# A change to a kernel

A Trainium2 kernel in raw Bass. Each change is traced through the code before it is run; then its result is given, and at the end why.

## The inputs

From the reference program:

~~~python
D_MODEL = 1024
BATCH = 1
SEQ = 512
DEPTH = 2
N_EVEN = (DEPTH + 1) // 2
N_ODD = DEPTH // 2
HGRN_HEADS = 4
HGRN_DK = 128
HGRN_DV = 128
HGRN_QK_WIDTH = HGRN_HEADS * HGRN_DK
HGRN_V_WIDTH = HGRN_HEADS * HGRN_DV
HGRN_CHUNK = 32
S5_WIDTH = D_MODEL // 2
S5_GROUP = 16
S5_GROUPS = S5_WIDTH // S5_GROUP
S5_STATE = 64
EVEN_PROJ = 2 * HGRN_QK_WIDTH + 2 * HGRN_V_WIDTH + S5_WIDTH
EVEN_MIX = HGRN_V_WIDTH + S5_WIDTH
GDN_HEADS = 8
GDN_DK = 128
GDN_DV = 128
GDN_QK = GDN_HEADS * GDN_DK
GDN_V = GDN_HEADS * GDN_DV
GDN_CONV = 4
GDN_CHUNK = 64
ODD_PROJ = 2 * GDN_QK + 2 * GDN_V + 2 * GDN_HEADS
PEER_HEADS = 8
PEER_NKEYS = 128
PEER_EXPERTS = PEER_NKEYS * PEER_NKEYS
PEER_DKEY = 256
PEER_DHALF = PEER_DKEY // 2
PEER_TOPK = 16
PEER_BLOCK = 128
RMS_EPS = 1e-6
L2_EPS = 1e-6
kernel_name = 'hybrid_hgrn2_s5_gdn_peer'
~~~

The reference program's inputs, by name, type and shape:

~~~text
x: float32 [1, 512, 1024]
norm_mix_w: float32 [2, 1024]
norm_ffn_w: float32 [2, 1024]
norm_out_w: float32 [1024]
ev_in_w: float32 [1, 1024, 2560]
ev_out_w: float32 [1, 1024, 1024]
hgrn_lb: float32 [2, 512]
hgrn_gn_w: float32 [1, 128]
s5_a_re: float32 [1, 32, 64]
s5_a_im: float32 [1, 32, 64]
s5_log_dt: float32 [1, 32]
s5_b_re: float32 [1, 32, 64, 16]
s5_b_im: float32 [1, 32, 64, 16]
s5_c_re: float32 [1, 32, 16, 64]
s5_c_im: float32 [1, 32, 16, 64]
s5_d: float32 [1, 32, 16]
s5_glu_w: float32 [1, 512, 512]
od_in_w: float32 [1, 1024, 4112]
od_out_w: float32 [1, 1024, 1024]
gdn_conv_w: float32 [1, 4, 3072]
gdn_a_log: float32 [1, 8]
gdn_dt_bias: float32 [1, 8]
gdn_gn_w: float32 [1, 128]
peer_wq: float32 [2, 1024, 2048]
peer_sub_keys: float32 [2, 2, 128, 128]
peer_u: float32 [2, 16384, 1024]
peer_v: float32 [2, 16384, 1024]
~~~

## The kernel

This version passes the check below. Parts that the changes do not touch are left out, as marked.

~~~python
import math
from contextlib import ExitStack
import concourse.bass as bass
from concourse import mybir
F32 = mybir.dt.float32
I32 = mybir.dt.int32
U32 = mybir.dt.uint32
ALU = mybir.AluOpType
ACT = mybir.ActivationFunctionType
AX = mybir.AxisListType
P = 128
D = 1024
T = 512
DC = D // P
# ... lines 15 to 20 left out
PH = 8
NK = 128
# ... lines 23 to 34 left out
HEADS = PH * TT
GT = 2 * P
ROUNDS = 2 * HEADS
ROUTE_SLOT = 11
NSLOT = 4
SMALL = [("norm_w", 5 * DC), ("s5_are", ST), ("s5_aim", ST), ("s5_ldt", ST), ("s5_d", 4),
         ("lb", 8), ("gn", 2), ("conv", 96), ("ab", 16), ("ba_w", DC * 16), ("keys", 4 * NK)]
SMALL_AT = {}
_at = 0
for _n, _w in SMALL:
    SMALL_AT[_n] = (_at, _w)
    _at += _w
NSMALL = _at
ARENA = 42888
class Chain:
    def __init__(self, eng, sem):
        self.eng, self.sem, self.base, self.k = eng, sem, 0, 0
    def link(self, ins):
        self.k += 1
        ins.then_inc(self.sem, 1)
# ... lines 55 to 61 stand in the diff
    return head_in_at(1, hd) + 5 if g else (-139, -132, -112, -100)[hd]
def state_at(g, st):
    return 6 + 7 * st if g else 4 * st - 134
def proj_at(g, x):
    if x[0] != "u":
        return head_in_at(g, x[0]) + 3 * x[1]
    return 1 + 3 * x[1] if g else (-170, -155, -128, -123)[x[1]]
PROJ = [("u", i) for i in range(4)] + [(hd, j) for hd in range(HG) for j in range(4)]
PROJ_N = {(g, x): 20 * g + n for g in range(2) for n, x in enumerate(sorted(PROJ, key=lambda x: proj_at(g, x)))}
def mixed_at(g):
    return state_at(g, ST) + 2
def first_at(m):
    return 16 * (17, 33)[m]
# ... lines 75 to 81 stand in the diff
    return back_at(m, p - 1) + 7 if p else first_at(m) + 11 + 6 * m
def z_at(m, c):
    if m == 0:
        return back_at(0, 3) + (14 + 1.5 * c if c < 3 else 35 + 1.5 * (c - 3))
    return first_at(1) + 11 + (1.5 * c if c < 4 else 9 + 2.5 * (c - 4))
def z_banks(m):
    return (0, 1, 2, 3) if m else (0, 1, 0, 1)
def gated(n):
    return n if n <= 4 else n + 4
def front_step(p):
    return 3 if p else 2.5
def out_at(gi):
    return (0, 126, z_at(0, DC) + 2, back_at(1, 3) + 34)[gi]
LONG_FROM = 46 * TOPK
def slot_of(at):
    return at % NS if at < LONG_FROM else (at - LONG_FROM) % NS_LONG
SLOT_BEFORE, SLOT_USE = {}, {}
_uses = {}
# ... lines 100 to 104 left out
def rows_at(t, i):
    return TOPK * PH * t + (-1, -0.5, 0.5, 1)[i]
def out_step(gi):
    return (0, 2.5, 2, 2)[gi]
def out_slot(gi):
    return spread(("even", 0, 1)[gi - 1])
def g_slot(g):
    return spread("even") if g else None
def weight_order():
    todo = []
    for g in range(2):
        for x in PROJ:
            at = x[1] if x[0] == "u" else (8, 4, 12, 16)[x[1]] + x[0]
            todo.append((spread("even")(proj_at(g, x)) if g else proj_at(g, x), 1, "e_mm", PROJ_N[g, x], at))
    for gi in range(4):
        for q in range(PH):
            for c in range(2):
                todo.append((query_at(gi, q) + 1.5 * c, 0, "q_mm", (PH * gi + q) * 2 + c,
                             (28, 84)[gi // 2] + 2 * q + c))
        if gi:
            for c in range(8):
                todo.append((out_slot(gi)(out_at(gi) + out_step(gi) * c), 1, "o_mm", 8 * (gi - 1) + c, (20, 76)[gi // 2] + c))
    for m in range(2):
        for p in range(4):
            for i in range(6):
                todo.append((spread(m)(front_at(m, p) + front_step(p) * i), 1, "m_mm", (4 * m + p) * 6 + i,
                             44 + 8 * (i // 2) + 2 * p + i % 2))
    todo.sort()
    return todo
WROUND = [int(x[0] // TOPK) for x in weight_order()]
# ... lines 135 to 143 stand in the diff
                todo += [(query_at(gi, q) + 1.5, "q", gi, q), (query_at(gi, q) + 4.5, "sc", gi, q)]
    for t in range(1, 2 * TT):
        todo += [(rows_at(t, i), "x", t, i) for i in range(4)]
    for t in range(2 * TT):
        todo += [(TOPK * (PH * t + 8) + (2, 3, 4.5)[i], "hy", t, i) for i in range(3)]
    todo.sort()
    return [x[1:] for x in todo]
SIDE = {x: n for n, x in enumerate(side_order())}
SIDE_MM = {}
_n = 0
for _x in SIDE:
    _n += _x[0] != "q"
    SIDE_MM[_x] = _n
def states_before(n):
    return 2 * min(n, 4) + max(n - 4, 0)
class Paced:
    def __init__(self, start, steps, slot=None):
        self.start, self.steps, self.slot = start, steps, slot or (lambda t: t)
        self.due = self.slot(start)
    def upto(self, now):
        while self.due <= now:
            step = next(self.steps, None)
            self.due = math.inf if step is None else self.slot(self.start + step)
def trunk(nc, xT, wall, glu_w, s5_b, s5_bt, s5_c, small, uv_tab, out):
    ctx = ExitStack()
    with ctx:
# ... lines 170 to 174 left out
        wring = sb("wring", [P, NSLOT, DC, P])
# ... lines 176 to 208 left out
        keys = small_in("keys").rearrange("p (l c k) -> p l c k", l=2, c=2)
# ... lines 210 to 237 left out
        def head_buf(g, hd, i, n=GT):
# ... lines 239 to 271 left out
        sc = region(0, 2 * PH, 2 * NK)
# ... lines 273 to 275 left out
        xn = region(7168, DC, GT)
        pq = region(9216, 2, GT)
# ... lines 278 to 316 left out
        def tl(j):
            return slice(P * j, P * j + P)
# ... lines 319 to 339 left out
        s = {n: sem(n) for n in (
# ... lines 341 to 345 left out
            "g_sq", "g_sum", "g_root", "mix1_ready", "out_added", "hsq_ready", "hsum", "h_root", "xn_ready",
            "first_w", "first_mm", "xn_first", "q_first",
            "q_mm", "m_mm", "o_mm", "side_mm", "side_done", "na_ready",
# ... lines 349 to 360 left out
        w_arrived = [sem(f"w_arrived{i}") for i in range(NSLOT)]
# ... lines 362 to 365 left out
        def _(sp):
            sp.dma_start(consts[:, :], small).then_inc(s["small_loaded"], 16)
            sp.dma_start(h[:, :, own_tokens(0)], xT[:, :, own_tokens(0)]).then_inc(x_loaded[0], 16)
            def load(n):
                if n >= NSLOT:
                    before = WEIGHTS[n - NSLOT]
                    sp.wait_ge(s[before[0]], before[1] + 1)
                sp.dma_start(wring[:, n % NSLOT, :, :], wall[WEIGHTS[n][2]]).then_inc(w_arrived[n % NSLOT], 16)
            for n in range(NSLOT):
# ... lines 375 to 382 left out
            for n in range(NSLOT, len(WEIGHTS)):
# ... lines 384 to 395 left out
            for r in range(ROUNDS + 1):
# ... lines 397 to 410 left out
                for n in range(NSLOT, len(WEIGHTS)):
                    if WROUND[n] == r:
                        load(n)
                t = (r - 9) // PH
                if r >= 41 and (r - 9) % PH == 0:
# ... lines 416 to 419 left out
        def _(pool):
# ... lines 421 to 437 left out
            def gather(g, k):
# ... lines 439 to 443 left out
                if at == LONG_FROM:
                    pool.wait_ge(s["xn_ready"], 4)
# ... lines 446 to 451 left out
            for r in range(ROUNDS):
                if r == 14:
                    row = zT[:, 0, 0:P].bitcast(I32)
                    col = zT[:, 0, P:2 * P].bitcast(I32)
                    pool.wait_ge(s["xn_ready"], 2)
# ... lines 457 to 461 left out
        def _(pe):
# ... lines 463 to 475 left out
            def weights(stream, count, half, o, rhs, first=True):
                n = WSLOT[stream, count]
                if half == 0:
                    pe.wait_ge(w_arrived[n % NSLOT], 16 * (n // NSLOT + 1))
                for k in range(4 * half, 4 * half + 4):
                    mm = pe.matmul(o, wring[:, n % NSLOT, k, :], rhs[k], start=(first and k == 0),
# ... lines 482 to 484 left out
            side = ps[7]
            def side_free(key):
                if SIDE[key]:
                    pe.wait_ge(s["side_done"], SIDE[key])
            def query(gi, q, c):
                if c == 0:
                    side_free(("q", gi, q))
                    pe.wait_ge(s["xn_ready"], gi + 1)
                for half in range(2):
                    weights("q_mm", (PH * gi + q) * 2 + c, half, side[:, GT * c:GT * c + GT],
                            [xn[:, k, :] for k in range(DC)])
            def scores(gi, q):
                side_free(("sc", gi, q))
                for j in range(4):
                    mm = pe.matmul(side[:, tl(j)], pq[:, j % 2, tl(j // 2)], keys[:, gi // 2, j % 2, :],
                                   start=(j == 0), stop=(j == 3), skip_group_check=True)
                mm.then_inc(s["side_mm"], 1)
            def to_rows(t, i):
                side_free(("x", t, i))
                if t == 0:
                    pe.wait_ge(s["xn_first"], 1)
                else:
                    pe.wait_ge(s["xn_ready"], t // 2 + 1)
                at = P * (t % 2) + 64 * (i // 2)
                for k in range(4):
                    for e in range(2):
                        mm = pe.matmul(side[64 * e:64 * e + 64, tl(k)], xn[:, 4 * (i % 2) + k, at:at + 64], ident[:, :],
                                       start=True, stop=True, skip_group_check=True)
                mm.then_inc(s["side_mm"], 1)
# ... lines 514 to 519 left out
            def swap_gates(g):
                pe.wait_ge(s["gate_found"], 2 * g + 1)
                if g:
                    pe.wait_ge(s["gate_found"], 2 * g)
                pe.matmul(ps[6][:, 8:16], swap, gate_hi, start=True, stop=True,
                          skip_group_check=True).then_inc(s["gate_mm"], 1)
            def values(g, b):
                at = g * TOPK + 2 * b
                pe.wait_ge(s["w_ready"], 8 * g + b + 1)
                if b == 0 and g and g % PH == 0:
                    pe.wait_ge(s["y_copied"], g // PH)
                for half in range(2):
                    for j in range(2):
                        mm = pe.matmul(ps[4 + half][64 * j:64 * j + 64, :], wdiag[:, b % PAIRS, j, :],
                                       pair_row(at + j, 1)[:, T * half:T * half + T],
                                       start=(g % PH == 0 and b == 0), stop=False, skip_group_check=True)
                        if half:
                            mm.then_inc(s["v_free"], 1)
            def finish(t, i):
                side_free(("hy", t, i))
                if i == 0:
                    pe.wait_ge(s["y_copied"], t + 1)
                if i < 2:
                    for k in range(4 * i, 4 * i + 4):
                        pe.matmul(side[:, tl(k % 4)], ycur[:, tl(k)], ident[:, :], start=(k % 4 == 0), stop=False,
                                  skip_group_check=True)
                        mm = pe.matmul(side[:, tl(k % 4)], ident[:, :], h[:, k, tl(t % TT)], start=False,
                                       stop=(k % 4 == 3), skip_group_check=True)
                else:
                    for k in range(DC):
                        mm = pe.matmul(side[:, 0:P], mean_d[:, :], ysq[:, k, :], start=(k == 0), stop=(k == DC - 1))
                mm.then_inc(s["side_mm"], 1)
# ... lines 552 to 694 left out
                yield 16
                pe.wait_ge(s["hg_sq"], n + 1)
                pe.matmul(b1[:, 0:GT], mean_h[:, :], head_cum(g, hd), start=True, stop=True).then_inc(s["hg_sum"], 1)
            def first_rows(t, half, chunks):
                banks = ((ps[0], ps[1]), (ps[2], ps[4]))[t]
                for c in chunks:
                    if half == 0:
                        pe.wait_ge(s["first_w"], 16 * (4 if c < 4 else DC))
                    for k in range(4 * half, 4 * half + 4):
                        mm = pe.matmul(banks[c // 4][:, tl(c % 4)], first_w[c][:, k, :], mix[0][k][:, tl(t)],
                                       start=(c % 4 == 0 and k == 0), stop=(k == DC - 1), skip_group_check=True)
                    if half and c % 4 == 3:
                        mm.then_inc(s["first_mm"], 1)
            def first_sum(t):
                for k in range(DC):
                    if k % 4 == 0:
                        pe.wait_ge(s["hsq_ready"], 2 * t + k // 4 + 1)
# ... lines 712 to 736 stand in the diff
                    o = ps[(6, 5)[n // 2]][:, GT * (n % 2):GT * (n % 2) + GT]
                    for k in ks:
                        mm = pe.matmul(o, glu_w2[0][:, k, P * n:P * n + P], uT[:, k, :], start=(n % 2 + k == 0),
                                       stop=(k == 3), skip_group_check=True)
                    return mm
                pe.wait_ge(s["s5_gelu"], 1)
                pe.wait_ge(s["glu_loaded"], 16)
                pe.wait_ge(s["root_ready"], 2)
                for n in (0, 1):
                    part(range(3), n)
                yield 1.5
                pe.wait_ge(s["hg_root"], 4)
                for n in (2, 3):
                    part(range(3), n)
                yield 5
                pe.wait_ge(s["mixh_ready"], 4)
                first_rows(0, 0, range(DC))
                yield 11.5
                pe.wait_ge(s["s5_gelu"], 2)
                for n in range(4):
                    mm = part((3,), n)
                    if n % 2:
                        mm.then_inc(s["s5_glu"], 1)
            def glu(g):
                pe.wait_ge(s["s5_gelu"], 3)
                pe.wait_ge(s["glu_loaded"], 32)
                for n in range(4):
                    o = ps[2 + n // 2][:, GT * (n % 2):GT * (n % 2) + GT]
                    for k in range(4):
                        mm = pe.matmul(o, glu_w2[1][:, k, P * n:P * n + P], uT[:, k, :], start=(k == 0), stop=(k == 3),
                                       skip_group_check=True)
                    if n % 2:
                        mm.then_inc(s["s5_glu"], 1)
                        if n == 1:
                            yield 1
            def gates_in(m):
                yield 10.5
                pe.wait_ge(s["tile_normed"], m + 1)
                if m:
                    pe.wait_ge(s["xn_ready"], 3)
# ... lines 777 to 966 left out
                for c in range(DC):
                    if c:
                        yield z * c
                    if c % 2 == 0 and c >= 4:
                        pe.wait_ge(s["out_added"], 4 * gi + c // 2 - 1)
                    for half in range(2):
                        weights("o_mm", 8 * gi - 8 + c, half, ps[c // 2 % 2][:, GT * (c % 2):GT * (c % 2) + GT],
                                mix[gi // 2])
                for i in range(4):
                    yield 8 * z + 1 + i
                    pe.wait_ge(s["hsq_ready"], 4 * gi + i + 1)
                    for e in range(2):
                        mm = pe.matmul(ps[2][:, 0:GT], mean_d[:, :], hsq[gi - 1][i][:, GT * e:GT * e + GT],
                                       start=(i + e == 0), stop=(i + e == 4), skip_group_check=True)
                mm.then_inc(s["hsum"], 1)
            paced = [Paced(proj_at(g, ("u", 0)), u_rows(g), g_slot(g)) for g in range(2)]
            paced += [Paced(-147.5, pair_weights()), Paced(-104, second_norm())]
# ... lines 984 to 990 stand in the diff
            paced += [Paced(front_at(m, p), front(m, p), spread(m)) for m in range(2) for p in range(4)]
            paced += [Paced(out_at(gi), out_rows(gi), out_slot(gi)) for gi in range(1, 4)]
            for x in range(-360, 0):
                for part in paced:
                    part.upto(x / 2)
            pe.wait_ge(s["s5_xy"], ST)
            first_rows(1, 0, range(3))
            pe.wait_ge(s["mixu_ready"], 2)
            first_rows(0, 1, range(DC))
            first_rows(1, 0, range(3, 6))
            first_sum(0)
            first_rows(1, 0, range(6, DC))
            first_rows(1, 1, range(2))
# ... lines 1004 to 1019 stand in the diff
                done = r // PH - 1 if r % PH == 0 and r else None
                for x in range(2 * TOPK):
                    k = x / 2
                    if k == 1 and r:
                        values(r - 1, 7)
                    if r < ROUNDS and k > 1 and k % 2 == 1:
                        values(r, int(k) // 2 - 1)
                    if k in (2, 3, 4.5) and done is not None:
                        finish(done, (2, 3, 4.5).index(k))
                    now = TOPK * r + k
                    for c in range(2):
                        if now - 1.5 * c in queries:
                            query(*queries[now - 1.5 * c], c)
                    if now - 4.5 in queries:
                        scores(*queries[now - 4.5])
                    if now in rows:
                        to_rows(*rows[now])
                    if k == 8.5 and r + 1 < ROUNDS:
                        swap_ids(r + 1)
                    if k == 12.5 and r + 1 < ROUNDS:
                        swap_gates(r + 1)
                    for part in paced:
                        part.upto(TOPK * r + k)
        @block.scalar
        def _(act):
# ... lines 1045 to 1072 left out
            side = ps[7]
# ... lines 1074 to 1078 left out
            def query(gi, q):
                act.wait_ge(s["q_mm"], (PH * gi + q) * 2 + 2)
                act.activation(pq, side[:, :].rearrange("p (c t) -> p c t", c=2), ACT.Copy).then_inc(s["side_done"], 1)
            def scores(gi, q):
                act.wait_ge(s["side_mm"], SIDE_MM["sc", gi, q])
                if gi:
                    act.wait_ge(s["ids_ready"], 2 * PH * (gi - 1) + PH + q + 1)
                act.activation(sc.rearrange("p (t g) k -> p t g k", t=2)[:, :, q, :],
                               side[:, :].rearrange("p (t k) -> p t k", t=2), ACT.Copy).then_inc(s["side_done"], 1)
            def to_rows(t, i):
                act.wait_ge(s["side_mm"], SIDE_MM["x", t, i])
                if t:
                    act.wait_ge(s["dot_done"], PH * TOPK * t - 1 + i // 2)
                act.activation(xrep[:, i // 2, T * (i % 2):T * (i % 2) + T], side[:, :],
                               ACT.Copy).then_inc(s["side_done"], 1)
# ... lines 1094 to 1100 left out
            def y_rows(t):
                act.wait_ge(s["v_free"], (t + 1) * PH * TOPK)
                if t > TT:
                    act.wait_ge(s["out_stored"], 16 * (t - TT))
                for i in range(2):
                    m = act.activation(ycur[:, T * i:T * i + T], ps[4 + i][:, :], ACT.Copy)
                m.then_inc(s["y_copied"], 1)
            def finish(t, i):
                act.wait_ge(s["side_mm"], SIDE_MM["hy", t, i])
                if i < 2:
                    src = side[:, :].rearrange("p (k t) -> p k t", k=4)
                    act.activation(h[:, 4 * i:4 * i + 4, tl(t % TT)], src, ACT.Copy)
                    act.activation(ysq[:, 4 * i:4 * i + 4, :], src, ACT.Square).then_inc(s["side_done"], 1)
                else:
# ... lines 1115 to 1117 left out
                    act.activation(root, side[:, 0:P], ACT.Ln, bias=eps_col).then_inc(s["side_done"], 1)
                    act.wait_ge(s["side_done"], SIDE["hy", t, i] + 1)
# ... lines 1120 to 1122 left out
            def u_rows(g):
                for i in range(4):
                    yield proj_at(g, ("u", i)) - proj_at(g, ("u", 0)) + 3
                    act.wait_ge(s["e_mm"], PROJ_N[g, ("u", i)] + 1)
                    act.activation(uT[:, i, :], u_bank(g, i), ACT.Copy).then_inc(s["u_ready"], 1)
            def pair_weights():
                for i in range(2):
                    act.wait_ge(s["ab_tr"], i + 1)
                    act.activation(baw[:, i], ps[(2, 7)[i]][:, :].rearrange("p (q t) -> p q t", q=4),
                                   ACT.Copy).then_inc(s["baw_ready"], 1)
                yield 0
            def head_in(g, hd):
# ... lines 1135 to 1152 left out
                act.activation(head_v(g, hd), b0[:, lo], ACT.Copy).then_inc(s["hg_v"], 1)
# ... lines 1154 to 1156 left out
            def head(g, hd):
# ... lines 1158 to 1170 left out
                act.activation(head_buf(g, hd, 4, 2 * GT), b1[:, :], ACT.Copy).then_inc(s["hg_trc"], 1)
# ... lines 1172 to 1179 left out
            def first_glu():
                act.wait_ge(s["s5_ysum"], 3)
                act.activation(uT[:, 0:3, :], uT[:, 0:3, :], ACT.Gelu).then_inc(s["s5_gelu"], 1)
                yield 12.5
                act.wait_ge(s["s5_ysum"], 4)
                act.activation(uT[:, 3, :], uT[:, 3, :], ACT.Gelu).then_inc(s["s5_gelu"], 1)
                for i in range(2):
                    yield 14 + i
                    act.wait_ge(s["s5_glu"], i + 1)
                    act.activation(sg[:, 2 * i:2 * i + 2, :], heads2(ps[(6, 5)[i]][:, :]),
                                   ACT.Sigmoid).then_inc(s["s5_sig"], 1)
            def first_norm(t):
                for i in range(2):
                    act.wait_ge(s["out_added"], 2 * t + i + 1)
                    act.activation(first_sq2[t][:, 4 * i:4 * i + 4, :], h[:, 4 * i:4 * i + 4, tl(t)],
                                   ACT.Square).then_inc(s["hsq_ready"], 1)
                act.wait_ge(s["hsum"], t + 1)
# ... lines 1197 to 1209 stand in the diff
                for i in range(2):
                    yield 2.5 + i
                    act.wait_ge(s["s5_glu"], 2 * g + i + 1)
                    act.activation(sg[:, 2 * i:2 * i + 2, :], heads2(ps[2 + i][:, :]),
                                   ACT.Sigmoid).then_inc(s["s5_sig"], 1)
            def gates_in(m):
                yield 11.5
                act.wait_ge(s["ba_mm"], m + 1)
                act.activation(beta_c, ps[2][:, 0:32].rearrange("p (t x) -> p t x", t=2)[:, :, 0:GH],
                               ACT.Sigmoid).then_inc(s["beta_ready"], 1)
                yield 12.5
                act.wait_ge(s["a_abs"], m + 1)
                own.link(act.activation(gt1, gt1, ACT.Exp, scale=-1.0))
                act.activation(gt1, gt1, ACT.Ln, bias=ones[:, 0:1]).then_inc(s["a_ln"], 1)
                yield 15.5
                act.wait_ge(s["dec_mm"], m + 1)
                both = ps[3][:, 0:32].rearrange("p (w t h) -> p w t h", w=2, t=2)
                act.activation(dec_c, both[:, 0], ACT.Copy)
# ... lines 1228 to 1232 left out
            def front(m, p):
                n, step = 4 * m + p, front_step(p)
                for i in range(3):
# ... lines 1236 to 1243 left out
                    mark(act.activation(raw_in(i)[:, :, 0:3], tails[:, i, 2 * p:2 * p + 2, :], ACT.Copy))
                    act.activation(raw_in(i)[:, :, 3:GT + 3], src, ACT.Copy)
                    if m == 0:
                        settled()
                        act.activation(tails[:, i, 2 * p:2 * p + 2, :], src[:, :, GT - 3:GT], ACT.Copy)
                    for e in range(2):
                        mm = act.activation(heads2(conv[i])[:, e, :], src[:, e, :], ACT.Copy,
# ... lines 1251 to 1275 left out
            def back(m, p):
                n = 4 * m + p
                hd = [2 * p + j // 2 for j in range(4)]
                for x in (inv, invT):
                    mm = act.activation(tiles4(x), ident[:, :].unsqueeze(1).to_broadcast([P, 4, P]), ACT.Copy)
# ... lines 1281 to 1297 left out
                for j in range(4):
                    act.activation(kbe[:, tl(j)], ps[1][:, tl(j)], ACT.Copy, scale=kbe_c[:, j % 2, hd[j]:hd[j] + 1])
                for j in range(4):
                    mm = act.activation(ktail[:, tl(j)], ps[1][:, tl(j)], ACT.Copy,
# ... lines 1302 to 1305 left out
                for j in range(4):
                    mm = act.activation(vb[:, tl(j)], ps[0][:, tl(j)], ACT.Copy,
                                        scale=beta_c[:, j % 2, hd[j]:hd[j] + 1])
                mm.then_inc(s["vb_ready"], 1)
                for l in range(1, 7):
                    yield 7.5 + 3 * (l - 1)
                    act.wait_ge(s["x_mm"], 7 * n + l + 1)
                    act.activation(xs, ps[2][:, :], ACT.Copy).then_inc(s["xs_copied"], 1)
                    if l == 5:
                        yield 8.5 + 3 * (l - 1)
                        act.wait_ge(s["y_mm"], 6 * n + l)
                        for lo in (0, 64):
                            a, b = slice(lo, lo + 32), slice(lo + 32, lo + 64)
                            act.activation(tiles4(inv)[b, :, a], tiles4(ps[3][:, :])[b, :, a], ACT.Copy)
                            mm = act.activation(tiles4(invT)[a, :, b], tiles4(ps[2][:, :])[a, :, b], ACT.Copy)
                        mm.then_inc(s["wt_act"], 1)
                    if l == 6:
                        yield 8.5 + 3 * (l - 1)
                        act.wait_ge(s["y_mm"], 6 * n + l)
                        act.activation(tiles4(invT)[0:64, :, 64:P], tiles4(ps[2][:, :])[0:64, :, 64:P],
                                       ACT.Copy).then_inc(s["wt_act"], 1)
                yield 26
                act.wait_ge(s["kc_mm"], n + 1)
                act.activation(kbT, ps[3][:, :], ACT.Copy, scale=-1.0).then_inc(s["kc_ready"], 1)
                for t in range(2):
# ... lines 1331 to 1333 left out
                    act.activation(vnew, heads2(ps[2][:, 0:GT]), ACT.Copy).then_inc(s["vn_ready"], 1)
                yield 30.5 + m / 2
                act.wait_ge(s["go_done"], n + 1)
                act.activation(xs, ps[3][:, :], ACT.Square).then_inc(s["g_sq"], 1)
                yield 32 + m / 2
                act.wait_ge(s["g_sum"], n + 1)
                own.link(act.activation(xs, ps[2][:, :], ACT.Ln, bias=eps_col))
                act.activation(xs, xs, ACT.Exp, scale=-0.5).then_inc(s["g_root"], 1)
            def out_rows(gi):
                z = out_step(gi)
                for i in range(4):
                    yield 2 * z * i + z + 3
                    act.wait_ge(s["out_added"], 4 * gi + i + 1)
                    act.activation(heads2(hsq[gi - 1][i]), h[:, 2 * i:2 * i + 2, own_tokens(gi)],
                                   ACT.Square).then_inc(s["hsq_ready"], 1)
                yield 8 * z + 5.5
                act.wait_ge(s["hsum"], gi + 2)
                own.link(act.activation(nrt, ps[2][:, 0:GT], ACT.Ln, bias=eps_col))
                act.activation(nrt, nrt, ACT.Exp, scale=-0.5).then_inc(s["h_root"], 1)
            paced = [Paced(proj_at(g, ("u", 0)), u_rows(g), g_slot(g)) for g in range(2)]
# ... lines 1354 to 1360 stand in the diff
            paced += [Paced(front_at(m, p), front(m, p), spread(m)) for m in range(2) for p in range(4)]
            paced += [Paced(out_at(gi), out_rows(gi), out_slot(gi)) for gi in range(1, 4)]
            for x in range(-360, 0):
# ... lines 1364 to 1379 stand in the diff
                done = r // PH - 1 if r % PH == 0 and r else None
                for x in range(2 * TOPK):
                    k = x / 2
                    if k == 0 and r:
                        gelus(r - 1, 7)
                    if r < ROUNDS and k >= 2 and k % 2 == 0:
                        gelus(r, int(k) // 2 - 1)
                    if k == 1 and done is not None:
                        y_rows(done)
                    if k in (2.5, 3.5, 5) and done is not None:
                        finish(done, (2.5, 3.5, 5).index(k))
                    if k == 7.5 and r + 1 < ROUNDS:
                        soft(r + 1)
                    now = TOPK * r + k
                    if now - 3.5 in queries:
                        query(*queries[now - 3.5])
                    if now - 5 in queries:
                        scores(*queries[now - 5])
# ... lines 1398 to 1401 left out
                    for part in paced:
                        part.upto(TOPK * r + k)
        @block.vector
        def _(dve):
# ... lines 1406 to 1648 left out
            def glu(g):
                yield 4
                for i in range(2):
                    dve.wait_ge(s["s5_sig"], 2 * g + (2 if g else i + 1))
                    x = uT[:, 2 * i:2 * i + 2, :]
                    mm = tt(x, x, sg[:, 2 * i:2 * i + 2, :], ALU.mult)
                    if i or g == 0:
                        mm.then_inc(s["mixu_ready"], 1)
                if g == 0:
                    mixer_in(1)
            def first_added(t):
                banks = ((ps[0], ps[1]), (ps[2], ps[4]))[t]
                for i in range(2):
                    dve.wait_ge(s["first_mm"], 2 * t + i + 1)
                    x = h[:, 4 * i:4 * i + 4, tl(t)]
                    tt(x, x, tiles4(banks[i][:, :]), ALU.add).then_inc(s["out_added"], 1)
            def first_apply(t):
                dve.wait_ge(s["h_root"], t + 1)
                dve.wait_ge(s["out_added"], 2 * t + 2)
                norm_apply(1, nrt[:, tl(t)], h[:, :, tl(t)], xn[:, :, tl(t)],
                           range(DC)).then_inc(s[("xn_first", "xn_ready")[t]], 1)
            def mark(ins):
                own.k += 1
                ins.then_inc(own.sem, 1)
            def settled():
# ... lines 1674 to 1680 stand in the diff
                    mark(m)
                    yield
                    settled()
                    for c in range(2):
                        m = dve.max_index(top_i[:, c, lo:lo + 8], top_v[:, c, lo:lo + 8], keyed[:, c, :])
                    mark(m)
                    yield
                    settled()
                    if lo == 0:
                        for c in range(2):
                            m = dve.match_replace(keyed[:, c, :], top_v[:, c, 0:8], keyed[:, c, :], LOWEST)
                        mark(m)
                        yield
                        settled()
                dve.tensor_copy(top_f, top_i)
                mark(tt(cand.rearrange("p (a b) -> p a b", a=TOPK),
                        top_v[:, 0, :].unsqueeze(2).to_broadcast([P, TOPK, TOPK]),
                        top_v[:, 1, :].unsqueeze(1).to_broadcast([P, TOPK, TOPK]), ALU.add))
# ... lines 1699 to 1725 left out
                for at, pos, _, _ in both:
# ... lines 1727 to 1731 left out
                for at, _, _, c in both:
# ... lines 1733 to 1736 left out
                for at, _, dst, _ in both:
# ... lines 1738 to 1756 left out
            def gates_across(g):
                dve.wait_ge(s["gate_mm"], g + 1)
                for hf in range(2):
                    m = dve.tensor_copy(other_half(gate[g % 2], hf), ps[6][64 * hf:64 * hf + 64, 8:16])
                m.then_inc(s["gate_found"], 1)
# ... lines 1762 to 1767 left out
            def dot(g, k):
                at = g * TOPK + k
                if g % PH == 0 and k < 2:
                    dve.wait_ge(s["side_done"], SIDE["x", g // PH, 2 * k + 1] + 1)
# ... lines 1772 to 1926 left out
            def out_rows(gi):
# ... lines 1928 to 1936 left out
                dve.wait_ge(s["side_done"], SIDE["x", 2 * gi - 1, 1] + 1)
                for i in range(4):
                    mm = norm_apply((1, 3)[gi // 2], nrt, h[:, :, own_tokens(gi)], xn, (2 * i, 2 * i + 1))
                    if i < 3:
                        yield 8 * z + 7.5 + i
                mm.then_inc(s["xn_ready"], 1)
            paced = [Paced(state_at(g, 0), states(g), g_slot(g)) for g in range(2)]
            paced += [Paced(head_at(g, hd), head(g, hd), g_slot(g)) for g in range(2) for hd in range(HG)]
            paced += [Paced(mixed_at(g), glu(g), g_slot(g)) for g in range(2)]
            paced += [Paced(14 * TOPK + 2, masks())]
            paced += [Paced(TOPK * (PH * t + 8), tile_done(t)) for t in (1, 3, 4, 5, 6)]
            paced += [Paced(first_at(m), gates_in(m), spread(m)) for m in range(2)]
            paced += [Paced(z_at(m, 0), z_in(m), spread(m)) for m in range(1)]
            paced += [Paced(back_at(m, p), back(m, p), spread(m)) for m in range(2) for p in range(4)]
            paced += [Paced(front_at(m, p), front(m, p), spread(m)) for m in range(2) for p in range(4)]
            paced += [Paced(out_at(gi), out_rows(gi), out_slot(gi)) for gi in range(1, 4)]
            for x in range(-360, 0):
                for part in paced:
                    part.upto(x / 2)
            first_added(0)
            first_apply(0)
            for _ in route(0):
                pass
# ... lines 1960 to 1968 stand in the diff
                        weights(r - 1, 7)
                    if r < ROUNDS and k >= 2 and k % 2 == 0:
# ... lines 1971 to 1976 stand in the diff
                        for _ in nxt:
                            pass
                    if k == ROUTE_SLOT:
                        nxt = route(r + 2) if r + 2 < ROUNDS else iter(())
                    next(nxt, None)
                    if k % 2 == 0:
                        next(nxt, None)
                    if r + 1 < ROUNDS and k == 9:
                        ids_across(r + 1)
                    if r + 1 < ROUNDS and k == 10:
                        gates(r + 1)
                    if r + 1 < ROUNDS and k == 14:
                        gates_across(r + 1)
                    for part in paced:
                        part.upto(TOPK * r + k + 0.5)
            for _ in tile_done(2 * TT - 1):
                pass
def host_layout(i):
    import numpy as np
    f = {k: np.asarray(v) for k, v in i.items()}
    def chunks(w):
        k, n = w.shape
        return w.reshape(k // P, P, n // P, P).transpose(2, 1, 0, 3)
# ... lines 2000 to 2017 left out
    parts = {
# ... lines 2019 to 2028 left out
        "keys": f["peer_sub_keys"].transpose(3, 0, 1, 2),
# ... lines 2030 to 2049 left out
~~~

## The check

Each version is built for the chip and then run in the instruction-level simulator with its race detector on. The run must end, and the outputs must be finite and agree with the reference within bounds. A version can fail by a data race, a semaphore race, a deadlock, NaN or inf, wrong values, a read of memory that it has not written, or a refusal by the build. The simulator fills memory that was never written with NaN and refuses most reads of bytes that still belong to an earlier tile.

## Change 1, to the kernel above

~~~diff
--- before.py
+++ after.py
@@ -55,7 +55,7 @@
         self.eng.wait_ge(self.sem, self.base + self.k)
 def query_at(gi, q):
     r = (-2, 11, 30, 46)[gi] + q
-    return 16 * r + (5 if r % 8 == 0 and r > 0 else 2)
+    return 16 * r + (6 if r == 0 else 5 if r % 8 == 0 and r > 0 else 2)
 def head_in_at(g, hd):
     return 13 + 25 * hd if g else (-167, -152, -119, -107)[hd]
 def head_at(g, hd):
@@ -75,7 +75,7 @@
 def spread(part):
     raw, at, by = SPREAD[part]
     return lambda t: at + (t - raw) * by
-SPREAD = {"even": (1, 1, 1.05), 0: (16 * 17, 16 * 16, 1.08), 1: (16 * 33, 16 * 32, 1.11)}
+SPREAD = {"even": (1, 8, 1.05), 0: (16 * 17, 16 * 16, 1.08), 1: (16 * 33, 16 * 32, 1.11)}
 def back_at(m, p):
     return first_at(m) + 32 + 6 * m + 34 * p
 def front_at(m, p):
@@ -135,9 +135,8 @@
 WEIGHTS = [x[2:] for x in weight_order()]
 WSLOT = {(x[0], x[1]): n for n, x in enumerate(WEIGHTS)}
 def side_order():
-    todo = [(-8, "q", 0, -1), (-7, "sc", 0, -1), (-6, "x", 0, 0), (-5.5, "x", 0, 1), (-5, "x", 0, 2), (-4.5, "x", 0, 3),
-            (-4, "q", 0, 0), (-3, "sc", 0, 0),
-            (-2, "q", 0, 1), (-1, "sc", 0, 1)]
+    todo = [(-10, "q", 0, -1), (-9, "sc", 0, -1), (-8, "q", 0, -2), (-7, "sc", 0, -2), (-6, "x", 0, 0), (-5.5, "x", 0, 1),
+            (-5, "x", 0, 2), (-4.5, "x", 0, 3), (4.5, "q", 0, 0), (6, "sc", 0, 0)]
     for gi in range(4):
         for q in range(PH):
             if gi or q > 1:
@@ -712,25 +711,39 @@
                     mm = pe.matmul(ps[(3, 5)[t]][:, 0:P], mean_d[:, :], first_sq2[t][:, k, :], start=(k == 0),
                                    stop=(k == DC - 1))
                 mm.then_inc(s["hsum"], 1)
-            def first_query(t):
-                side_free(("q", 0, t - 1))
-                pe.wait_ge(s[("xn_first", "xn_ready")[t]], 1)
+            def first_query(hd):
+                side_free(("q", 0, -1 - hd))
+                pe.wait_ge(s["xn_first"], 1)
                 for c in range(2):
-                    n = WSLOT["q_mm", c]
-                    if t == 0:
-                        pe.wait_ge(w_arrived[n % NSLOT], 16 * (n // NSLOT + 1))
+                    n = WSLOT["q_mm", 2 * hd + c]
+                    pe.wait_ge(w_arrived[n % NSLOT], 16 * (n // NSLOT + 1))
                     for k in range(DC):
-                        mm = pe.matmul(side[:, GT * c + P * t:GT * c + P * t + P], wring[:, n % NSLOT, k, :],
-                                       xn[:, k, tl(t)], start=(k == 0), stop=(k == DC - 1), skip_group_check=True)
-                    if t:
+                        mm = pe.matmul(side[:, GT * c:GT * c + P], wring[:, n % NSLOT, k, :], xn[:, k, tl(0)],
+                                       start=(k == 0), stop=(k == DC - 1), skip_group_check=True)
+                mm.then_inc(s["q_first"], 1)
+            def first_scores(hd):
+                side_free(("sc", 0, -1 - hd))
+                for j in range(2):
+                    mm = pe.matmul(side[:, tl(j)], pq[:, j, 0:P], keys[:, 0, j, :], start=(j == 0), stop=(j == 1),
+                                   skip_group_check=True)
+                mm.then_inc(s["side_mm"], 1)
+            def two_heads():
+                side_free(("q", 0, 0))
+                pe.wait_ge(s["xn_ready"], 1)
+                for hd in range(2):
+                    for c in range(2):
+                        if hd + c:
+                            yield 1.5 * (2 * hd + c)
+                        n, at = WSLOT["q_mm", 2 * hd + c], GT * c + P * hd
+                        for k in range(DC):
+                            mm = pe.matmul(side[:, at:at + P], wring[:, n % NSLOT, k, :], xn[:, k, tl(1)],
+                                           start=(k == 0), stop=(k == DC - 1), skip_group_check=True)
                         mm.then_inc(s["q_mm"], 1)
-                if t == 0:
-                    mm.then_inc(s["q_first"], 1)
-            def first_scores(t):
-                side_free(("sc", 0, t - 1))
-                for j in (2 * t, 2 * t + 1):
-                    mm = pe.matmul(side[:, tl(j)], pq[:, j % 2, tl(t)], keys[:, 0, j % 2, :], start=(j % 2 == 0),
-                                   stop=(j % 2 == 1), skip_group_check=True)
+                yield 6
+                side_free(("sc", 0, 0))
+                for j in range(4):
+                    mm = pe.matmul(side[:, tl(j)], pq[:, j % 2, tl(j // 2)], keys[:, 0, j % 2, :], start=(j == 0),
+                                   stop=(j == 3), skip_group_check=True)
                 mm.then_inc(s["side_mm"], 1)
             def first_glu():
                 def part(ks, n):
@@ -984,7 +997,7 @@
             paced += [Paced(state_at(g, 0) - 2.5, states(g), g_slot(g)) for g in range(2)]
             paced += [Paced(head_in_at(g, hd), head_in(g, hd), g_slot(g)) for g in range(2) for hd in range(HG)]
             paced += [Paced(head_at(g, hd), head(g, hd), g_slot(g)) for g in range(2) for hd in range(HG)]
-            paced += [Paced(-80, first_glu()), Paced(mixed_at(1) + 1, glu(1), g_slot(1))]
+            paced += [Paced(-80, first_glu()), Paced(mixed_at(1) + 1, glu(1), g_slot(1)), Paced(0.5, two_heads())]
             paced += [Paced(first_at(m), gates_in(m), spread(m)) for m in range(2)]
             paced += [Paced(z_at(m, 0), z_in(m), spread(m)) for m in range(2)]
             paced += [Paced(back_at(m, p), back(m, p), spread(m)) for m in range(2) for p in range(4)]
@@ -1004,16 +1017,13 @@
             first_query(0)
             first_scores(0)
             first_rows(1, 1, range(2, DC))
+            first_query(1)
             swap_ids(0)
+            first_scores(1)
             for i in range(4):
                 to_rows(0, i)
+            swap_gates(0)
             first_sum(1)
-            swap_gates(0)
-            first_query(1)
-            first_scores(1)
-            query(0, 1, 0)
-            query(0, 1, 1)
-            scores(0, 1)
             queries = {query_at(gi, q): (gi, q) for gi in range(4) for q in range(PH) if gi or q > 1}
             rows = {rows_at(t, i): (t, i) for t in range(1, 2 * TT) for i in range(4)}
             for r in range(ROUNDS + 1):
@@ -1197,13 +1207,20 @@
                 act.wait_ge(s["hm_ready"], 4)
                 own.link(act.activation(nrt[:, tl(t)], ps[(3, 5)[t]][:, 0:P], ACT.Ln, bias=eps_col))
                 act.activation(nrt[:, tl(t)], nrt[:, tl(t)], ACT.Exp, scale=-0.5).then_inc(s["h_root"], 1)
-            def first_query(t):
-                act.wait_ge(s[("q_first", "q_mm")[t]], t + 1)
-                act.activation(pq[:, :, tl(t)], side[:, :].rearrange("p (c t) -> p c t", c=2)[:, :, tl(t)],
+            def first_query(hd):
+                act.wait_ge(s["q_first"], hd + 1)
+                act.activation(pq[:, :, 0:P], side[:, :].rearrange("p (c t) -> p c t", c=2)[:, :, 0:P],
                                ACT.Copy).then_inc(s["side_done"], 1)
-            def first_scores(t):
-                act.wait_ge(s["side_mm"], SIDE_MM["sc", 0, t - 1])
-                act.activation(sc[:, PH * t, :], side[:, GT * t:GT * t + GT], ACT.Copy).then_inc(s["side_done"], 1)
+            def first_scores(hd):
+                act.wait_ge(s["side_mm"], SIDE_MM["sc", 0, -1 - hd])
+                act.activation(sc[:, hd, :], side[:, 0:GT], ACT.Copy).then_inc(s["side_done"], 1)
+            def two_heads():
+                act.wait_ge(s["q_mm"], 4)
+                act.activation(pq, side[:, :].rearrange("p (c t) -> p c t", c=2), ACT.Copy).then_inc(s["side_done"], 1)
+                yield 1.5
+                act.wait_ge(s["side_mm"], SIDE_MM["sc", 0, 0])
+                act.activation(sc[:, PH:PH + 2, :], side[:, :].rearrange("p (g k) -> p g k", g=2),
+                               ACT.Copy).then_inc(s["side_done"], 1)
             def glu(g):
                 act.wait_ge(s["s5_ysum"], 8)
                 act.activation(uT, uT, ACT.Gelu).then_inc(s["s5_gelu"], 1)
@@ -1354,7 +1371,7 @@
             paced += [Paced(-147, pair_weights()), Paced(-112, second_norm())]
             paced += [Paced(head_in_at(g, hd), head_in(g, hd), g_slot(g)) for g in range(2) for hd in range(HG)]
             paced += [Paced(head_at(g, hd), head(g, hd), g_slot(g)) for g in range(2) for hd in range(HG)]
-            paced += [Paced(-81.5, first_glu()), Paced(mixed_at(1), glu(1), g_slot(1))]
+            paced += [Paced(-81.5, first_glu()), Paced(mixed_at(1), glu(1), g_slot(1)), Paced(6, two_heads())]
             paced += [Paced(first_at(m), gates_in(m), spread(m)) for m in range(2)]
             paced += [Paced(z_at(m, 0), z_in(m), spread(m)) for m in range(2)]
             paced += [Paced(back_at(m, p), back(m, p), spread(m)) for m in range(2) for p in range(4)]
@@ -1364,16 +1381,13 @@
                 for part in paced:
                     part.upto(x / 2)
             first_norm(0)
-            first_query(0)
-            first_scores(0)
+            for hd in range(2):
+                first_query(hd)
+                first_scores(hd)
             for i in range(4):
                 to_rows(0, i)
             soft(0)
             first_norm(1)
-            first_query(1)
-            first_scores(1)
-            query(0, 1)
-            scores(0, 1)
             queries = {query_at(gi, q): (gi, q) for gi in range(4) for q in range(PH) if gi or q > 1}
             rows = {rows_at(t, i): (t, i) for t in range(1, 2 * TT) for i in range(4)}
             for r in range(ROUNDS + 1):
@@ -1674,7 +1688,7 @@
                 dve.wait_ge(own.sem, own.base + own.k)
             def route(g):
                 keyed = sc[:, g % (2 * PH), :].rearrange("p (c k) -> p c k", c=2)
-                dve.wait_ge(s["side_done"], SIDE["sc", g // (2 * PH), g % PH if g else -1] + 1)
+                dve.wait_ge(s["side_done"], SIDE["sc", g // (2 * PH), {0: -1, 1: -2, PH: 0, PH + 1: 0}.get(g, g % PH)] + 1)
                 for lo in (0, 8):
                     for c in range(2):
                         m = dve.max(top_v[:, c, lo:lo + 8], keyed[:, c, :])
@@ -1960,9 +1974,9 @@
             ids_across(0)
             first_added(1)
             gates(0)
-            first_apply(1)
-            gates_across(0)
             nxt = route(1)
+            for _ in range(6):
+                next(nxt)
             for r in range(ROUNDS + 1):
                 for k in range(TOPK):
                     if r and k == 0:
@@ -1971,6 +1985,9 @@
                         weights(r, k // 2 - 1)
                     if r < ROUNDS:
                         dot(r, k)
+                    if r == 0 and k == 0:
+                        first_apply(1)
+                        gates_across(0)
                     for part in paced:
                         part.upto(TOPK * r + k)
                     if k == 8:
~~~

### Trace

1. Diff inventory, in order.
- `query_at`: head (0,2), whose `r` is 0, moves from 2 to 6.
- `SPREAD["even"]`: the start for g=1 moves from 1 to 8.
- `side_order`: new keys ("q",0,-2) and ("sc",0,-2). ("q",0,0) is at 4.5 and ("sc",0,0) at 6; the (0,1) keys are gone.
- PE `first_query(hd)`, `first_scores(hd)`, `two_heads`: bank `ps[7]`, `wring`, `xn`, `pq`; semaphores `q_first`, `q_mm`, `side_mm`.
- PE `paced`: gains `Paced(0.5, two_heads())`.
- PE preamble: order changed, and `query(0,1,*)` and `scores(0,1)` removed.
- ACT `first_query`, `first_scores`, `two_heads`: `pq`, `sc` rows 0, 1, 8, 9, semaphore `side_done`. ACT gains `Paced(6, two_heads())` and a changed preamble.
- DVE `route`: new key map. `first_apply(1)` and `gates_across(0)` move to r=0, k=0 after `dot`, and route(1) is advanced six steps beforehand.

2. Numbering of `SIDE`. The sorted start is q-1=0, sc-1=1, q-2=2, sc-2=3, x0..x3=4..7, q00=8 (time 4.5), sc00=9 (time 6). Next comes ("q",0,2) at `query_at + 1.5` = 7.5, number 10, then ("sc",0,2) at 10.5, number 11. Row keys for t=1 begin at 127. `SIDE_MM` counts sc-1=1, sc-2=2, x=3..6, sc00=7, sc02=8.

3. Preamble on bank 7. PE head 0: the q-1 wait is skipped (number 0), 16 matmuls run, `q_first` becomes 1. ACT copies into `pq[:, :, 0:P]`, `side_done` 1. PE scores wait for 1, then `side_mm` 1. ACT writes `sc[:,0]`, `side_done` 2. PE head 1 waits for 2 and raises `q_first` to 2, ACT reaches 3, scores raise `side_mm` to 2, ACT reaches 4. Can the second `pq` copy overtake the first scores' read? It waits for `q_first` 2, on a matmul behind those scores; the Trainium skill's TensorE page says matmuls complete in program order. Closed. The four row copies bring `side_done` to 8.

4. Ring slots for the first four query halves. Their times are -30, -28.5, -14 and -12.5. The g=0 projections are at -123 or before, and g=1 now starts at 8. So counts 0..3 are four consecutive entries and fit `NSLOT = 4`. The next reload of each slot waits on `s[before[0]], before[1] + 1`, so on `q_mm` 1..4, raised only by `two_heads`, after its own reads. Both users see the slots intact. `two_heads` has no arrival wait, but `first_query` already waited on the same slots on the same engine. Closed.

5. DVE move. Before round 0, `ids_across(0)`, `first_added(1)`, `gates(0)` and six steps of route(1) run. Does route(1) depend on `first_apply(1)`? It waits for `SIDE["sc",0,-2] + 1` = 4, reached in the preamble. Does `dot(0,0)` need tile half 1? It waits for `SIDE["x",0,1] + 1` = 6, also from the preamble, where `to_rows(0,i)` waits only for `xn_first`. After it comes `first_apply(1)`, waiting `h_root` 2. PE issues `first_sum(1)` after `swap_gates(0)`, which needs `gate_found` 1; that belongs to the gate work of the preamble. ACT `first_norm(1)` follows `soft(0)`. `gates_across(0)` waits `gate_mm` 1, already issued on PE. The printed lines show no cycle here, and `xn_ready` reaches 1.

6. Timing of PE `two_heads`. `Paced.upto` sets `self.due = self.slot(self.start + step)`, so each yield is an offset from the start 0.5, not from the preceding step. At 0.5 the first piece waits `side_done` 8 and `xn_ready` 1, and raises `q_mm` to 1. The yields 1.5, 3 and 4.5 give 2.0, 3.5 and 5.0, with `q_mm` 2, 3, 4. Then `yield 6` gives due 6.5 for the scores.

7. Does anything else claim bank 7 on PE between 5.0 and 6.5? `queries` holds `query_at(0,2)`, with `r = -2 + 2 = 0`, hence 6. In round 0 at x=12, k=6, `now` is 6 and `if now - 1.5 * c in queries` holds for c=0, so `query(0,2,0)` is issued at k=6. The paced scores come at x=13, k=6.5. The query is therefore ahead of the `two_heads` scores in the PE program.

8. What does that query wait for? `if c == 0: side_free(("q", gi, q))` becomes `pe.wait_ge(s["side_done"], 10)`. Of those ten increments, eight come from the preamble. The ninth is ACT `two_heads` at 6: `q_mm` ≥ 4 is met, it copies `pq` and raises `side_done` to 9. The tenth is its second piece at 6+1.5=7.5: `act.wait_ge(s["side_mm"], SIDE_MM["sc", 0, 0])`, that is 7.

9. Where does `side_mm` 7 come from? The preamble gives 2 scores plus 4 rows, 6. The seventh is the `mm.then_inc(s["side_mm"], 1)` of PE `two_heads`, after `yield 6`. It stands behind the blocked wait of step 8 in the PE stream. PE waits for `side_done` 10, ACT waits for `side_mm` 7, and neither can arrive.

10. Could another increment open the wait? The other printed `side_done` writers are ACT `query`, `scores`, `to_rows` and `finish`. ACT `query(0,2)` is at 9.5 and waits `q_mm` ≥ 6, which needs the blocked PE query; the rest are later still on ACT. If ACT ran past 7.5, the tenth would exist already, so nothing later can supply it. Could the first `two_heads` pieces be late, or the scores early? Its slot is the identity, and the generator's order is fixed in Python. The wait ahead of the scores is certain.

11. Operands and values elsewhere. ACT writes `sc[:, PH:PH + 2, :]` from [P,2,256], which matches. PE writes head hd, half c at `GT*c + P*hd`, so `pq[:, c, P*hd:...]` holds head hd, and scores j use `tl(j // 2)`: heads match. Each `start=(k == 0)` in bank 7 clears bits, not data, over the whole bank, by the Trainium skill's PSUM page; the finished neighbouring columns keep their values. `route` maps 8 and 9 to sc00, matching rows 8 and 9. The map is sound, but the sc00 copy is never reached.

12. Weighing. The preamble, ring and moved DVE pieces show no fault in the printed lines. The single finding is a closed wait cycle in round 0: the PE query of head 2 at k=6 stands before the `two_heads` scores at k=6.5, while its bank-7 turn is numbered after them. It holds on every schedule because both queues are in program order. The forecast is a hang in round 0.

Verdict before the run: it deadlocks (chance of passing: 3 in 100).

### Result

The version deadlocked.

~~~text
DeadlockException: Deadlock detected!
simulate(): machine quiescent with 25 timeline(s) still parked — deadlock:
  core 0 I-121: parked on SemWait { wait: SyncWait { sync_type: semaphore, id: 159, ant_name: Some("q_mm"), wait_mode: sem_ge_imm, wait_value: Some(5), wait_reg: None }, receive_overhead_ns: 0 }
  core 0 I-12571: parked on SemWait { wait: SyncWait { sync_type: semaphore, id: 162, ant_name: Some("side_mm"), wait_mode: sem_ge_imm, wait_value: Some(7), wait_reg: None }, receive_overhead_ns: 8 }
  core 0 I-15966: parked on SemWait { wait: SyncWait { sync_type: semaphore, id: 174, ant_name: Some("gelu_ready"), wait_mode: sem_ge_imm, wait_value: Some(4), wait_reg: None }, receive_overhead_ns: 7 }
[cut]
~~~

## Trying a fix

Steps 7 to 9 found it: the `side_mm` wait for 7 is ACT `two_heads`' second piece. The printed, cut message shows no `side_done` line. The PE scores must precede `query(0, 2, 0)` at 6; `yield 5` puts them at 5.5, leaving the bank-7 numbering intact.

~~~diff
--- before.py
+++ after.py
@@ -740,5 +740,5 @@
                                            start=(k == 0), stop=(k == DC - 1), skip_group_check=True)
                         mm.then_inc(s["q_mm"], 1)
-                yield 6
+                yield 5
                 side_free(("sc", 0, 0))
                 for j in range(4):
~~~

At 5.5 the scores wait for `side_done` 9 from the ACT piece at 6, which the failed run passed with PE stopped at its query. They raise `side_mm` to 7, ACT raises `side_done` to 10, and the query starts. The `sc` copy of head 2 then comes at 11, the slot where `route(2)` begins on DVE. A hidden aliasing of `sc` row 1 or the moved `first_apply(1)` remains the larger risk, though no printed line shows one. Chance of passing: 86 in 100.

The patched version passed the check.

The run passed on the simulator (the patched version was not run on a chip), so the new order breaks the wait cycle and neither forecast risk showed. The patch cures the fault and keeps the change whole. The PE scores, at 5.5, now stand 0.5 after the last query half at 5.0 instead of 1.5, ahead of ACT's copy at 6. No printed line needs the same mend.

## Why change 1 failed

The deciding rule comes from the code: a wait cannot precede, in one engine's program, the instruction its value depends on. Before the change all three score calls, `first_scores(0)`, `first_scores(1)` and `scores(0, 1)`, stood in the preamble, ahead of every round. A chip would hang too, since no increment can arrive.

The trace in hindsight. The forecast was right, and for the real cause. Steps 7 to 9 decided it, and the patched version, which changes one offset, passed.

Step 4 is false in "The g=0 projections are at -123 or before". Head 3 begins at -107 and its fourth part is at -107 + 9 = -98. The four query halves, from -30 to -12.5, remain consecutive, so its conclusion stands.

Step 5 rested partly on left-out lines: the gate work that raises `gate_found`, and `ids_across`. The failing run passed into round 0, so the preamble did not block. Its words "waits only for `xn_first`" are too strong: `to_rows(0, i)` also waits for its bank-7 turn through `side_free`. The preamble copies supply those increments, so the conclusion stands.

To carry over. When work on a bank with numbered turns moves from a preamble into timed pieces, list each engine's actual issue times, offsets added to the start, and compare them with the turn numbers, including neighbours such as the next head's query.
